# A change to a kernel

A Trainium2 kernel in raw Bass. Each change is traced through the code before it is run; then its result is given, and at the end why.

## The inputs

From the reference program:

~~~python
D_MODEL = 1024
BATCH = 1
SEQ = 256
DEPTH = 2
DEC_BATCH = 8
DEC_SEQ = 8
PAST_LEN = 256
PAGE_SIZE = 128
N_MIXERS = 2
N_ATTN_LAYERS = (DEPTH + 1) // 2
N_RET_LAYERS = DEPTH // 2
ATTN_HEADS = 16
ATTN_HEAD_DIM = 64
ATTN_WIDTH = ATTN_HEADS * ATTN_HEAD_DIM
IDX_HEADS = 8
IDX_DIM = 64
IDX_TOPK_MAX = 256
Q_BLOCK = 128
ROPE_THETA = 10000.0
ATTN_IN = 3 * ATTN_WIDTH + IDX_HEADS * IDX_DIM + IDX_DIM + IDX_HEADS
RET_HEADS = 4
RET_QK_DIM = D_MODEL // RET_HEADS
RET_V_DIM = 2 * D_MODEL // RET_HEADS
RET_CHUNK = 128
RET_IN = 2 * RET_HEADS * RET_QK_DIM + 2 * RET_HEADS * RET_V_DIM
N_EXPERTS = 16
N_GROUPS = 4
EXPERTS_PER_GROUP = N_EXPERTS // N_GROUPS
TOPK_EXPERTS = 2
EXPERT_DIM = D_MODEL // 2
DEEPNORM_ALPHA = (2 * DEPTH) ** 0.25
DEEPNORM_BETA = (8 * DEPTH) ** -0.25
LN_EPS = 1e-5
kernel_name = "hybrid_dsa_retention_moe_step"
F32 = jnp.float32
_drawn_inputs = setup_inputs
def setup_inputs(seed: int = 0) -> dict:
    key = jax.random.key(seed)
    ks = jax.random.split(key, 24)
    n_pages = PAST_LEN // PAGE_SIZE
    used = DEC_BATCH * n_pages
    pool = used + used // 4
    def nrm(k, shape, scale):
        return jax.random.normal(k, shape, F32) * scale
    return {
        'x_prompt': nrm(ks[0], (BATCH, SEQ, D_MODEL), 1.0),
        'x_sample': nrm(ks[1], (DEC_BATCH, DEC_SEQ, D_MODEL), 1.0),
        'cache_k': nrm(ks[2], (N_ATTN_LAYERS, pool, PAGE_SIZE, ATTN_HEADS, ATTN_HEAD_DIM), 1.0),
        'cache_v': nrm(ks[3], (N_ATTN_LAYERS, pool, PAGE_SIZE, ATTN_HEADS, ATTN_HEAD_DIM), 1.0),
        'cache_idx_k': nrm(ks[4], (N_ATTN_LAYERS, pool, PAGE_SIZE, IDX_DIM), 1.0),
        'state_ret': nrm(ks[5], (N_RET_LAYERS, DEC_BATCH, RET_HEADS, RET_QK_DIM, RET_V_DIM), 0.3),
        'page_table': jax.random.permutation(ks[6], pool)[:used].reshape(DEC_BATCH, n_pages).astype(jnp.int32),
        'w_in_attn': nrm(ks[7], (N_ATTN_LAYERS, D_MODEL, ATTN_IN), D_MODEL ** -0.5),
        'w_out_attn': nrm(ks[8], (N_ATTN_LAYERS, ATTN_WIDTH, D_MODEL), ATTN_WIDTH ** -0.5 * DEEPNORM_BETA),
        'w_in_ret': nrm(ks[9], (N_RET_LAYERS, D_MODEL, RET_IN), D_MODEL ** -0.5),
        'ret_norm_gain': 1.0 + nrm(ks[10], (N_RET_LAYERS, RET_HEADS * RET_V_DIM), 0.02),
        'w_out_ret': nrm(ks[11], (N_RET_LAYERS, RET_HEADS * RET_V_DIM, D_MODEL), (RET_HEADS * RET_V_DIM) ** -0.5 * DEEPNORM_BETA),
        'w_router': nrm(ks[12], (D_MODEL, N_EXPERTS), D_MODEL ** -0.5),
        'b_router': nrm(ks[13], (N_EXPERTS,), 0.01),
        'w_exp_gate': nrm(ks[14], (DEPTH, N_EXPERTS, D_MODEL, EXPERT_DIM), D_MODEL ** -0.5),
        'w_exp_up': nrm(ks[15], (DEPTH, N_EXPERTS, D_MODEL, EXPERT_DIM), D_MODEL ** -0.5),
        'w_exp_down': nrm(ks[16], (DEPTH, N_EXPERTS, EXPERT_DIM, D_MODEL), EXPERT_DIM ** -0.5 * DEEPNORM_BETA),
        'ln_gain': 1.0 + nrm(ks[17], (DEPTH, 2, D_MODEL), 0.02),
        'ln_bias': nrm(ks[18], (DEPTH, 2, D_MODEL), 0.02),
    }
def setup_inputs(seed=0):
    import zlib
    import numpy as np
    out = dict(_drawn_inputs(seed))
    spreads = {}
    factors = {'ret_norm_gain': 5.353}
    for name, (base, spread) in spreads.items():
        noise = np.random.default_rng([zlib.crc32(name.encode()), seed]).standard_normal(out[name].shape)
        drawn = base * np.exp(spread * noise) if base else spread * noise
        out[name] = __import__('jax').numpy.asarray(drawn.astype(out[name].dtype))
    for name, factor in factors.items():
        out[name] = (out[name] * factor).astype(out[name].dtype)
    return out
~~~

## The kernel

This version passes the check below. Parts that the changes do not touch are left out, as marked.

~~~python
from contextlib import ExitStack
import numpy as np
import concourse.bass as bass
from concourse import mybir
ALU = mybir.AluOpType
ACT = mybir.ActivationFunctionType
AX = mybir.AxisListType.X
F32 = mybir.dt.float32
F32R = mybir.dt.float32r
I32 = mybir.dt.int32
D = 1024
KC = D // 128
PROMPT, NSEQ, DSEQ = 256, 8, 8
SAMPLE = NSEQ * DSEQ
TOK = PROMPT + SAMPLE
# ... lines 16 to 21 left out
RH, RQ, RV = 4, 256, 512
NE, NGRP, EPG, ED = 16, 4, 4, 512
# ... lines 24 to 30 left out
IN_ORDER = (6, 7, 0, 1, 2, 3, 4, 5)
# ... lines 32 to 37 left out
def plan_slots():
    place, before, high, high_before, held = {}, {}, {}, {}, {}
    def load(key, s):
        place[key], before[key], held[s] = s, held.get(s), key
    def rounded(key, s):
        high[key], high_before[key], held[s] = s, held.get(s), key
# ... lines 44 to 52 left out
    for s, where in enumerate((1, 2, 0, 5, 4, 3, 1, 2)):
# ... lines 54 to 68 left out
    for n, where, copy_at in ((0, 0, 2), (1, 1, 3), (2, 5, 4), (3, 0, 2)):
# ... lines 70 to 74 left out
PLACE, BEFORE, HIGH, HIGH_BEFORE = plan_slots()
PARTED = [("in", u) for u in IN_ORDER] + [("rin", n) for n in range(12)] + [("rout", n) for n in range(4)]
WIDE = 256 + 2 * SAMPLE
LOW_X = KC * WIDE
# ... lines 79 to 88 left out
def last_product(unit):
    kind, u = unit
    if kind in ("moe0", "moe1"):
        p, what = u // 6, u % 6 // 2
        return (("gate", "up", "down")[what], int(kind[3]), p) + ((1,) if what == 2 else ())
    return {"in": ("in", IN_ORDER.index(u) if kind == "in" else 0, 2), "cache": ("pv_s", u), "out": ("proj", 0, 1, u),
# ... lines 95 to 101 stand in the diff
NTH = {tile: i for i, tile in enumerate(sum(IN_TILES, []))}
def turned_at(n, t):
    return {0: [], 2: [(0, t)], 3: [(1, t), (2, t)], 7: []}.get(n, [(n - 1, t)])
def attended(n):
    return n % 2, n // 2
def psum_uses():
    count, use = [0] * 8, {}
    def take(key, bank):
        use[key] = (bank, count[bank])
        count[bank] += 1
# ... lines 112 to 186 left out
    for n in range(8):
        for t in range(3):
# ... lines 189 to 197 stand in the diff
        take(("rstate", h, 1), 2)
        take(("ro", h, 0), 3)
        take(("ro", h, 1), 4)
    take(("sinner",), 1)
    take(("so", 0), 6)
# ... lines 203 to 218 stand in the diff
        for t in range(3):
# ... lines 220 to 223 left out
USE = psum_uses()
COMMON = {"ident": 128, "tri": 128, "iota": TOK, "first16": NE, "first4": NGRP, "valid": 3}
# ... lines 226 to 232 stand in the diff
    pos = pos.reshape(3, 128)
    def rope(d):
        inv = f(10000.0) ** (-np.arange(0, d, 2, dtype=f) / f(d))
# ... lines 236 to 240 left out
    c = {"ident": np.eye(128), "tri": (i[:, None] < i[None, :]), "iota": np.tile(np.arange(TOK) + 1, (128, 1)),
         "first16": np.tile(NE - np.arange(NE), (128, 1)), "first4": np.tile(NGRP - np.arange(NGRP), (128, 1)),
# ... lines 243 to 257 left out
    lg = np.log(1.0 - 2.0 ** (-5.0 - np.arange(RH)))
    ks = 1.0 / 16.0
# ... lines 260 to 265 left out
    sd[:64] = np.where((d8 >= 0) & inseq, np.exp(d8 * lg[None, :, None]) * ks, 0)
    c["sdecay"] = sd.reshape(128, -1)
    qd = np.exp((np.arange(DSEQ) + 1)[None, None, :] * lg[:, None, None]).repeat(2, 1)
# ... lines 269 to 276 stand in the diff
def nth(key, p):
    if isinstance(p, int):
        return USE[key(p)]
    (b, n1), (_, n2) = USE[key(1)], USE[key(2)]
# ... lines 281 to 285 left out
    (b, n1), (_, n2) = USE[key(1)], USE[key(2)]
# ... lines 287 to 296 left out
        self.eng, self.sem, self.n = eng, sem, 0
# ... lines 298 to 301 left out
def build(nc, A, O):
    with ExitStack() as ctx:
        def sb(name, width, dt=F32, rows=128):
            return ctx.enter_context(nc.sbuf_tensor(name, [rows, width], dt))
        def sem(name):
            return ctx.enter_context(nc.semaphore(name))
# ... lines 308 to 314 left out
        def single(a):
            return bass.AP(as_parts[a.tensor.name][:, :].tensor, a.offset, [list(d) for d in a.ap])
# ... lines 317 to 327 left out
        ARENA = 22030
        narrow = nc.alloc_sbuf_tensor_at("narrow_parts", [128, KC * W_KW], F32R, offset=-(-nc.sbuf_base // 32) * 32)
        arena = sb_with_parts("arena", ARENA)
        bank = [ctx.enter_context(nc.psum_tensor(f"bank{b}", [128, 512], F32)) for b in range(8)]
        X = Xt[:, :].rearrange("p (t d) -> p t d", t=3)
        XT = XTt[:, :].rearrange("p (c t) -> p c t", c=KC)
# ... lines 334 to 338 left out
        def slot(s):
            return ring[:, s * SLOT:(s + 1) * SLOT]
        XLOW = slot(3)[:, 0:LOW_X].rearrange("p (c t) -> p c t", c=KC)
        at = [0]
        def part(width, start=None):
            if start is not None:
                at[0] = start
            a = arena[:, at[0]:at[0] + width]
            at[0] += width
            assert at[0] <= ARENA, at[0]
            return a
# ... lines 350 to 362 left out
        here = at[0]
# ... lines 364 to 368 left out
        here = at[0]
# ... lines 370 to 407 left out
        RC = columns(part(sum(RET_C.values()), 0), RET_C)
# ... lines 409 to 411 left out
        kt = kt_flat.rearrange("p (t h d) -> p t h d", t=3, h=RH)
        rqT = part(KC * TOK).rearrange("p (c t) -> p c t", c=KC)
# ... lines 414 to 420 left out
        kd = part(D).rearrange("p (h d) -> p h d", h=RH)
        st_out = part(1024).rearrange("p (b n) -> p b n", b=2)
        here = at[0]
# ... lines 424 to 426 left out
        SG = [arena[:, 512:1024], arena[:, at[0] - 512:at[0]]]
# ... lines 428 to 434 stand in the diff
        state_stored = [[sem(f"state_stored{s}_{half}") for half in range(2)] for s in range(NSEQ)]
# ... lines 436 to 445 left out
        r_ready, rk_ready = sem("r_ready"), sem("rk_ready")
# ... lines 447 to 457 left out
        over = [{e: sem(f"over_{e}{L}") for e in ("gate", "up", "down", "pe", "act", "dve")} for L in range(2)]
# ... lines 459 to 465 stand in the diff
        extra_landed = [sem("extra_landed0"), sem("extra_landed1")]
        ys_high, oht_ready = sem("ys_high"), sem("oht_ready")
        half_ready, silu_ready = sem("half_ready"), sem("silu_ready")
        NIN = len(IN_ORDER)
        block = ctx.enter_context(nc.Block())
        NPAIR = NE // 2
        def wait_full(eng, *key):
            b, n = USE[key]
            eng.wait_ge(bank_full[b], n + 1)
            return bank[b]
        def wait_emptied(eng, *key):
            b, n = USE[key]
            eng.wait_ge(bank_free[b], n + 1)
# ... lines 479 to 497 left out
        def weights(key):
            at = LOW_X if key == ("in", 7) else 0
            return slot(PLACE[key])[:, at:at + KC * width_of(key)].rearrange("p (k n) -> p k n", k=KC)
        def rounded(key):
            if key == ("in", 7):
                return narrow[:, :].rearrange("p (k n) -> p k n", k=KC)
            return single(slot(HIGH[key]).rearrange("p (k n) -> p k n", k=KC))
        def wait_landed(eng, key):
            eng.wait_ge(landed[PLACE[key]], LANDED[key])
        def wait_let_go(eng, key):
            if key and key[0] == "state":
                for half in range(2):
                    eng.wait_ge(state_stored[key[1]][half], 16)
            elif key and key[0] == "rout" and key[1] % 2 == 0:
                eng.wait_ge(rout_used, key[1] // 2 + 1)
# ... lines 513 to 524 stand in the diff
            if t < 2:
                cols = slice(t * 128, t * 128 + 128)
# ... lines 527 to 530 left out
        def high_part(act, d):
            key = PARTED[d]
            if d:
                wait_landed(act, key)
            wait_let_go(act, HIGH_BEFORE[key])
            for i, k in enumerate(first_lines() if d == 0 else [slice(0, KC)]):
# ... lines 537 to 545 stand in the diff
        def overflow_any(eng, L):
            eng.wait_ge(most_ready, L + 1)
            return eng.value_load(most[0:1, L:L + 1], min_val=0, max_val=TOK) > SLOTS
# ... lines 549 to 597 left out
        def _(sp):
# ... lines 599 to 601 left out
            for kind, u in STREAM:
# ... lines 603 to 612 left out
                where = PLACE[kind, u]
# ... lines 614 to 639 left out
        def _(pool):
# ... lines 641 to 676 left out
            pool.dma_start(arena[:, 0:sum(RET_C.values())], A["c_ret"]).then_inc(ret_c_in, 16)
            pool.dma_start(gain, A["ret_norm_gain"][0].rearrange("(c p) -> p c", p=128), allow_slow_non_contiguous=True).then_inc(gain_in, 16)
            def store_state(s):
                for half in range(2):
                    wait_emptied(pool, "update", s, 4 * half + 3)
                    pool.dma_start(state_rows(O["state_s"], s, half),
                                   weights(("state", s))[:, 4 * half:4 * half + 4, :]).then_inc(state_stored[s][half], 16)
            def store_prompt_state(h):
                for c in range(2):
# ... lines 686 to 697 stand in the diff
            pool.wait_ge(x_ready, 18)
# ... lines 699 to 704 left out
            for b in range(2):
                pool.wait_ge(sto_stored[b], RH * 16)
            for s in range(NSEQ):
                for half in range(2):
                    pool.wait_ge(state_stored[s][half], 16)
            pool.wait_ge(y_stored, 3 * 16)
        def wait_expert_landed(eng, L, j, p, parity, half):
            if j >= 2:
                eng.wait_ge(landed[j], p * 16 + LANDED[f"moe{L}", j])
            elif parity:
                eng.wait_ge(extra_landed[j], half * 16 + (NPAIR // 2 * L + 1) * 16)
            else:
                eng.wait_ge(landed[j], half * 16 + LANDED[f"moe{L}", j])
        def before_overflow(key, L):
            keys = list(USE)
            return keys.index(key) <= keys.index(("scatter", L, NPAIR - 1, 5))
        def experts_pe(pe, L, fill, full):
# ... lines 722 to 754 left out
            def scatter(q, key_p, tiles=range(6)):
                for j in tiles:
# ... lines 757 to 760 left out
                    to, half = single(OHT[:, t * 128:t * 128 + r]), slice(h * 512, (h + 1) * 512)
# ... lines 762 to 876 left out
        def _(pe):
            def fill(key):
                b, n = USE[key]
                if n:
                    pe.wait_ge(bank_free[b], n)
                return bank[b]
            def full(key):
                return bank_full[USE[key][0]]
# ... lines 885 to 901 left out
            def route(L):
                def tile(t):
# ... lines 904 to 907 left out
                    for k in range(KC):
                        if k % 4 == 0:
                            wait_emptied(pe, f"x{2 * L + 1}", t, k // 4)
                        last = pe.matmul(ps[0:r, t * NE:(t + 1) * NE], XT[:, k, t * 128:t * 128 + r], wrt[:, k * NE:(k + 1) * NE],
                                         start=(k == 0), stop=(k == KC - 1))
# ... lines 913 to 919 stand in the diff
                        lines(k // 2)
                    if len(w) == 1:
                        pairs = [(0, 0)]
                    else:
                        pairs = [(0, 0), (0, 1), (1, 0)] if t < 2 else [(1, 0), (1, 1)]
# ... lines 925 to 930 stand in the diff
                            for j in range(2):
                                last = pe.matmul(ps[64 * j:64 * j + 64, 0:256], x(t, a, k), w[c][:, k, 256 * j:256 * j + 256], **at)
                return last
            def parts(key):
                return [rounded(key), single(weights(key))]
            def x_parts(t, part, k):
# ... lines 937 to 960 left out
            def prompt_index(qt, cc):
# ... lines 962 to 967 left out
                for j in range(2):
                    for par in range(2):
                        own = slice(64 * par, 64 * par + 64)
# ... lines 971 to 977 left out
            def together(t):
                keys, ps = PARTED[1:3], [fill(("in", n, t)) for n in (1, 2)]
                pairs = [(0, 0), (0, 1), (1, 0)] if t < 2 else [(1, 0), (1, 1)]
# ... lines 981 to 987 left out
            for tiles in IN_TILES:
# ... lines 989 to 992 left out
                lines = None
                if n == 0:
                    wait_emptied(pe, "x0", t, 1)
                    wait_emptied(pe, "x0", t, 0)
                    if t == 0:
                        lines = lambda i: pe.wait_ge(first_low_ready, i + 1)
# ... lines 999 to 1023 left out
            def scores(n):
# ... lines 1025 to 1027 left out
                for par in range(2):
                    own = slice(64 * par, 64 * par + 64)
# ... lines 1030 to 1064 left out
            for s in range(NSEQ + 1):
# ... lines 1066 to 1083 left out
                if s < NSEQ:
# ... lines 1085 to 1091 left out
                    for i in range(2):
                        for g in range(4):
                            c, own = 2 * g + i, slice(32 * g, 32 * g + 32)
# ... lines 1095 to 1140 left out
            for n in range(8):
                pe.wait_ge(low_ready, NIN + n)
                for t in range(3):
# ... lines 1144 to 1148 left out
                    if 0 < n <= 4:
# ... lines 1150 to 1156 left out
                        last.then_inc(full(("rturn", i, t)), 1)
            for t in range(3):
                for n in range(4):
                    wait_emptied(pe, "rturn", n, t)
                for n in range(4, 8):
                    wait_emptied(pe, "rin", n, t)
# ... lines 1163 to 1168 left out
            so = [fill(("so", g)) for g in range(2)]
            def state(s):
# ... lines 1171 to 1196 stand in the diff
                    pe.matmul(ps[:, 0:256], rkT[:, 2 * h + c, 0:128], rqT[:, 2 * h + c, 0:256], start=(c == 0), stop=(c == 1))
                for c in range(2):
                    last = pe.matmul(ps[:, 256:384], rkT[:, 2 * h + c, 128:256], rqT[:, 2 * h + c, 128:256], start=(c == 0), stop=(c == 1))
                last.then_inc(full(("inner", h)), 1)
                if h == 0:
                    pe.wait_ge(kd_ready, 1)
# ... lines 1203 to 1208 left out
                ps = fill(("ro", h, 0))
                pe.matmul(ps[:, :], inn[:, 0:128], v[:, 0, h, :], start=True, stop=True).then_inc(full(("ro", h, 0)), 1)
                ps = fill(("ro", h, 1))
# ... lines 1212 to 1220 stand in the diff
                else:
                    pe.wait_ge(sample_go, n + 1)
                ps = fill(("oturn", n, t))
                r = ROWS[t]
                for c in range(4):
                    last = pe.transpose(ps[:, c * 128:c * 128 + r], v[0:r, t, n, c * 128:(c + 1) * 128], ident[0:r, 0:r])
# ... lines 1227 to 1240 stand in the diff
                    turn_o(*TURNS_O[i])
            for t in range(3):
                turn_o(2, t)
            for u in range(2):
                banks = [fill(("proj", 1, t, u)) for t in range(3)]
                for kh in range(2):
# ... lines 1247 to 1253 stand in the diff
                        return single((rlow[c // 4][:, c % 4, :] if part else roT[:, c, :])[:, t * 128:t * 128 + 128])
# ... lines 1255 to 1257 left out
                    for t in TILES:
                        last = project(banks[t], t, gated, parts(("rout", 2 * u + kh)), start=(kh == 0), stop=(kh == 1),
                                       lines=first_turned if u == kh == 1 and t == TILES[-1] else None)
# ... lines 1261 to 1332 left out
        def _(act):
            step = Chain(act, act_step)
            def copy(out, in_):
                return act.activation(out, in_, ACT.Copy)
# ... lines 1337 to 1439 left out
            for s in range(NSEQ + 1):
                if s < NSEQ:
# ... lines 1442 to 1444 left out
                    for j in range(3):
                        ps = wait_full(act, "kturn", s, j)
                        copy(KT[:, 2 * j:2 * j + 2, 0:PAST], ps[:, :].rearrange("p (c k) -> p c k", c=2)).then_inc(freed(("kturn", s, j)), 1)
                if s:
# ... lines 1449 to 1451 left out
                    copy(PT[0:64, b % 2, 256:384], ps[0:64, 256:384]).then_inc(freed(("pturn_s", b)), 1)
# ... lines 1453 to 1462 left out
            turned("x1", TILES[2:], rounded=False)
            experts_act(act, 0, round_x)
# ... lines 1465 to 1472 stand in the diff
                    k = 3 * n + t
# ... lines 1474 to 1477 left out
                    else:
                        staged(("rin", n, t), t, v[:, t, n - 4, :])
                    if 0 < n <= 4:
                        i, r = n - 1, ROWS[t]
# ... lines 1482 to 1502 stand in the diff
                        act.wait_ge(sto_stored[c], 16 * h)
                    copy(st_out[:, c, :], ps[:, :]).then_inc(freed(("rstate", h, c)), 1)
# ... lines 1505 to 1509 left out
            def sample_outputs():
                deviation(RH + 1)
                for g in range(2):
                    for h in range(RH):
                        ps = bank[USE["so", g][0]]
                        o = 32 * h
                        last = act.activation(v[32 * g:32 * g + 32, 2, h, :], ps[o:o + 32, :], ACT.Identity,
                                              bias=rst[o:o + 32, g, 16:17], scale=rst[o:o + 32, g, 15:16])
                    last.then_inc(freed(("so", g)), 1)
            def gate(n, t):
                key = ("rin", 8 + n, t)
                ps = wait_full(act, *key)
                if t < 2:
                    k = 2 * n + t
                    if k >= 2:
                        act.wait_ge(go_ready, k - 1)
# ... lines 1526 to 1532 stand in the diff
                cols, high = gated_places(n, t)
                copy(single(high), rlow[n][:, :, cols]).then_inc(ro_high, 1)
            wait_emptied(act, "sinner")
            head(0)
# ... lines 1537 to 1545 stand in the diff
            gate(3, 1)
# ... lines 1547 to 1552 stand in the diff
            for i in range(6, 12):
# ... lines 1554 to 1566 left out
        def bass_step(a, start, count, stride, width):
            part, _ = a.ap[0], a.ap[1]
# ... lines 1569 to 1731 left out
        def _(dve):
# ... lines 1733 to 1750 left out
            def fold(count, key, out, width=512):
                dve.wait_ge(half_ready, count)
                ps, out = bank[USE[key][0]], out[0:64, 0:width]
                dve.tensor_tensor(out, out, ps[64:128, 0:width], ALU.add).then_inc(freed(key), 1)
# ... lines 1755 to 1943 left out
            def norm(L, k):
                j = 2 * L + k
                order = range(3) if k else TILES
                def summed(t, u):
                    r = ROWS[t]
                    ps = wait_full(dve, "proj", L, t, u)
                    parts = [(u * 512, 512, 0)] if t < 2 or L else [(u * 512, 256, 0), (u * 512 + 256, 256, 64)]
# ... lines 1951 to 2014 left out
            for n in range(4):
                low_part(dve, NIN + n + 1)
                for t in range(3):
# ... lines 2018 to 2020 left out
                    wait_emptied(dve, "rin", n, t)
                    if k == 0:
                        dve.wait_ge(ret_c_in, 16)
                    if k >= 1:
                        dve.wait_ge(rk_ready, k)
                    if n < 2:
                        if k >= 2:
                            wait_full(dve, "rturn", (k - 2) // 3, (k - 2) % 3)
# ... lines 2029 to 2033 left out
            fold(NIN + 5, ("rin", 4, 2), v[:, 2, 0, :])
            for t in range(2):
                for n in (2, 3):
# ... lines 2037 to 2071 stand in the diff
                if s < NSEQ - 1:
                    keys_of(s + 1)
# ... lines 2074 to 2076 left out
            def scales(count):
                dve.wait_ge(rstd, count)
                step(dve.reciprocal(rst[:, 0:2, 15:16], rst[:, 0:2, 14:15]))
                dve.scalar_tensor_tensor(out=rst[:, 0:2, 16:17], in0=rst[:, 0:2, 12:13], scalar=-1.0, in1=rst[:, 0:2, 15:16],
                                         op0=ALU.mult, op1=ALU.mult).then_inc(rnmr, 1)
            def head(h):
                ps = wait_full(dve, "inner", h)
                dve.tensor_tensor(inn[:, 0:256], ps[:, 0:256], RC["decay"][:, h * 256:(h + 1) * 256], ALU.mult)
# ... lines 2085 to 2091 stand in the diff
                moments_of(1, wait_full(dve, "ro", h, 1)).then_inc(rvar, 1)
                scales(h + 1)
            def sample_outputs():
                for t in range(2):
                    wait_emptied(dve, "ro", RH - 1, t)
                step(moments_of(0, wait_full(dve, "so", 0)))
                moments_of(1, wait_full(dve, "so", 1)).then_inc(rvar, 1)
                scales(RH + 1)
            def gate(n, t):
                wait_emptied(dve, "rin", 8 + n, t)
                wait_emptied(dve, "ro", n, t)
                dve.tensor_tensor(v[:, t, n, :], v[:, t, n, :], SG[t], ALU.mult).then_inc(go_ready, 1)
            def half(n):
                dve.wait_ge(half_ready, NIN + 8 + n + 1)
                key = ("rin", 8 + n, 2)
                dve.tensor_tensor(sample_gate(n), sample_gate(n), bank[USE[key][0]][64:128, :], ALU.add).then_inc(freed(key), 1)
            def sample_gated(n):
                if n == 0:
                    for g in range(2):
                        wait_emptied(dve, "so", g)
                dve.wait_ge(silu_ready, n + 1)
                dve.tensor_tensor(v[0:64, 2, n, :], v[0:64, 2, n, :], sample_gate(n), ALU.mult).then_inc(sample_go, 1)
                dve.wait_ge(sample_go, n + 1)
            def gained(n, t):
# ... lines 2116 to 2118 left out
                if n == 2 and t == 0:
                    for c in range(2):
                        dve.wait_ge(sto_stored[c], 16 * RH)
                dve.tensor_tensor(rlow[n][:, :, cols], ps[:, :].rearrange("p (c t) -> p c t", c=4)[:, :, 0:r],
                                  gain[:, 4 * n:4 * n + 4].unsqueeze(2).to_broadcast([128, 4, r]), ALU.mult).then_inc(freed(("oturn", n, t)), 1)
            def gated_low(i):
                n, t = TURNS_O[i]
                dve.wait_ge(ro_high, i + 1)
                cols, high = gated_places(n, t)
# ... lines 2128 to 2144 stand in the diff
                gained(*TURNS_O[i])
            gate(3, 0)
# ... lines 2147 to 2194 left out
~~~

## The check

Each version is built for the chip and then run in the instruction-level simulator with its race detector on. The run must end, and the outputs must be finite and agree with the reference within bounds. A version can fail by a data race, a semaphore race, a deadlock, NaN or inf, wrong values, a read of memory that it has not written, or a refusal by the build. The simulator fills memory that was never written with NaN and refuses most reads of bytes that still belong to an earlier tile.

## Change 1, to the kernel above

~~~diff
--- before.py
+++ after.py
@@ -95,7 +95,8 @@
             "rin": ("rin", u, 2), "rout": ("proj", 1, 1, u // 2)}[kind]
 TILES = (0, 2, 1)
 RANK = [TILES.index(t) for t in range(3)]
-STATES = [(0, 1), (2, 3, 4), (5, 6, 7)]
+CARRIED = {(0, 0): 0, (0, 1): 1, (1, 0): 2, (1, 1): 3, (2, 0): 4, (2, 1): 5, (2, 2): 6, (3, 0): 7}
+UPDATE_BANKS = ((5, 2, 1, 3), (5, 2, 4, 3), (5, 4, 3, 0))
 TURNS_O = [(0, 0), (0, 1), (1, 0), (1, 1), (0, 2), (1, 2)] + [(n, t) for n in (2, 3) for t in range(3)]
 INDEX_AT = {(3, 2): [(0, 0)], (4, 0): [(0, 1)], (4, 1): [(1, 0)], (4, 2): [(1, 1)]}
 IN_TILES = [[(0, t)] for t in range(3)] + [[(1, t), (2, t)] for t in range(3)] + [[(n, t)] for n in range(3, 8) for t in range(3)]
@@ -189,9 +190,6 @@
             take(("rin", n, t), (3 * n + t) % 4)
             if 0 < n <= 4:
                 take(("rturn", n - 1, t), 4 + (3 * n + t) % 2)
-    def state(s, last=False):
-        for j in range(8):
-            take(("update", s, j), ((5, 0, 1, 2) if last else (3, 4, 5, 2))[j % 4])
     def head(h):
         take(("inner", h), 0)
         take(("rstate", h, 0), 1)
@@ -203,16 +201,13 @@
     take(("so", 1), 7)
     head(0)
     for n in range(4):
-        take(("rin", 8 + n, 0), 0)
+        for t in range(3):
+            take(("rin", 8 + n, t), t)
+            if (n, t) in CARRIED:
+                for j in range(8):
+                    take(("update", CARRIED[n, t], j), UPDATE_BANKS[t][j % 4])
         if n < 3:
-            state(STATES[n][0])
-        take(("rin", 8 + n, 1), 1)
-        take(("rin", 8 + n, 2), 2)
-        if n < 3:
-            state(STATES[n][1])
             head(n + 1)
-            for i in STATES[n][2:]:
-                state(i, True)
     for i, (n, t) in enumerate(TURNS_O):
         take(("oturn", n, t), (5, 3, 4)[i % 3] if i < 4 else (6, 7, 3)[i % 3])
     for u in range(2):
@@ -226,7 +221,7 @@
 ATTN_C = {"rope": 3 * 2 * 32, "causal": 512, "scausal": KEYS, "rep": 128, "ofseq": NSEQ,
           "wsel": NSEQ * 64, "hrep": 128, "hsel": 4}
 RET_C = {"rrope": 3 * 2 * 128, "sdecay": RH * 64, "decay": RH * 256, "qdecay": 2 * RH * DSEQ,
-         "kdecay": 2 * RH, "ksel": NSEQ * RH}
+         "kdecay": 2 * RH, "k8": RH, "kmask": 4}
 def constants():
     f = np.float32
     pos = np.concatenate([np.arange(PROMPT), PAST + np.arange(SAMPLE) % DSEQ, np.zeros(64, int)])
@@ -269,8 +264,8 @@
     c["qdecay"] = np.tile(qd.reshape(1, -1), (128, 1))
     kd = 255 - i[:, None, None] - 128 * np.arange(2)[None, :, None]
     c["kdecay"] = (np.exp(kd * lg[None, None, :]) * ks).reshape(128, -1)
-    k8 = np.exp((DSEQ - 1 - i % DSEQ)[:, None, None] * lg[None, None, :]) * ks
-    c["ksel"] = np.where((i[:, None] % SAMPLE // DSEQ == np.arange(NSEQ)[None, :])[:, :, None], k8, 0).reshape(128, -1)
+    c["k8"] = np.exp((DSEQ - 1 - i % DSEQ)[:, None] * lg[None, :]) * ks
+    c["kmask"] = i[:, None] % 32 // DSEQ == np.arange(4)[None, :]
     pack = lambda names: np.concatenate([np.asarray(c[n], f).reshape(128, names[n]) for n in names], 1)
     return pack(COMMON), pack(ATTN_C), pack(RET_C)
 GAMMA8 = [float(np.exp(DSEQ * np.log(1.0 - 2.0 ** (-5.0 - h)))) for h in range(RH)]
@@ -428,7 +423,10 @@
         rlow = [kt_flat[:, n * 4 * WIDE:(n + 1) * 4 * WIDE] for n in range(2)]
         rlow += [arena[:, at_kd:at_kd + 4 * WIDE], arena[:, here + 1024:here + 1024 + 4 * WIDE]]
         rlow = [a.rearrange("p (c t) -> p c t", c=4) for a in rlow]
-        QM = part(RH * 2 * NSEQ * 32, here).rearrange("p (x s t) -> p x s t", x=RH * 2, s=NSEQ)
+        QM = part(RH * 2 * 4 * 32, here).rearrange("p (x s t) -> p x s t", x=RH * 2, s=4)
+        eighths = lambda a: a.rearrange("p (c q) -> p c q", c=KC)
+        stacked_v = [eighths(single(a)) for a in (part(512), part(512), arena[:, 0:512])] + [single(XT[:, :, PROMPT:TOK])]
+        stacked_k = [kt[:, 2], slot(3)[:, LOW_X:LOW_X + D].rearrange("p (h d) -> p h d", h=RH)]
         bank_full = [sem(f"bank_full{b}") for b in range(8)]
         bank_free = [sem(f"bank_free{b}") for b in range(8)]
         landed = [sem(f"landed{i}") for i in range(NRING)]
@@ -459,7 +457,10 @@
         sto_stored = [sem("sto_stored0"), sem("sto_stored1")]
         rvar, rstd, rnmr, o_ready = sem("rvar"), sem("rstd"), sem("rnmr"), sem("o_ready")
         qm_ready, kd_ready, go_ready = sem("qm_ready"), sem("kd_ready"), sem("go_ready")
-        twice_ready, sample_go = sem("twice_ready"), sem("sample_go")
+        sample_go = sem("sample_go")
+        k_scaled, k_high, k_low = sem("k_scaled"), sem("k_high"), sem("k_low")
+        v_high, v_low = sem("v_high"), sem("v_low")
+        gate_high, gate_low = sem("gate_high"), sem("gate_low")
         high_ready, low_ready, first_low_ready, x_high = (sem("high_ready"), sem("low_ready"), sem("first_low_ready"),
                                                           sem("x_high"))
         ro_high, ro_ready, rout_used = sem("ro_high"), sem("ro_ready"), sem("rout_used")
@@ -513,12 +514,11 @@
             elif key:
                 wait_full(eng, *last_product(key))
         def sample_gate(n):
-            if n % 2:
-                return arena[32 * n - 32:32 * n + 32, 0:512]
             return v[64:128, 2, n, :]
         def update_of(j):
-            h, c = 2 * (j // 4) + j % 2, j // 2 % 2
-            return h, c, slice(64 * (j % 2), 64 * (j % 2) + 64)
+            return 2 * (j // 4) + j % 2, j // 2 % 2
+        def stack_rows(half):
+            return slice(32 * half, 32 * half + 32), slice(32 - 32 * half, 64 - 32 * half), slice(64, 96)
         def state_rows(states, s, half):
             return states[s, 2 * half:2 * half + 2].rearrange("h (c p) n -> p (h c) n", p=128)
         def gated_places(n, t):
@@ -537,9 +537,21 @@
                 if d == 0:
                     act.wait_ge(first_in[i], 16)
                 act.activation(rounded(key)[:, k], weights(key)[:, k], ACT.Copy).then_inc(high_ready, 1)
+        def high_half(act, n, half):
+            key, k = ("rin", n), slice(4 * half, 4 * half + 4)
+            if half == 0:
+                wait_landed(act, key)
+                wait_let_go(act, HIGH_BEFORE[key])
+            act.activation(rounded(key)[:, k], weights(key)[:, k], ACT.Copy).then_inc(gate_high, 1)
+        def low_half(dve, n, half):
+            key, k = ("rin", n), slice(4 * half, 4 * half + 4)
+            dve.wait_ge(gate_high, 2 * (n - 9) + half + 1)
+            dve.tensor_tensor(single(weights(key)[:, k]), weights(key)[:, k], rounded(key)[:, k], ALU.subtract).then_inc(gate_low, 1)
+        def whole_parts(d):
+            return d - (3 if d >= NIN + 12 else 0)
         def low_part(dve, d):
             key = PARTED[d]
-            dve.wait_ge(high_ready, d + KC // 2)
+            dve.wait_ge(high_ready, whole_parts(d) + KC // 2)
             dve.tensor_tensor(single(weights(key)), weights(key), rounded(key), ALU.subtract).then_inc(low_ready, 1)
         def expert_slot(j):
             return slot(j).rearrange("p (k n) -> p k n", k=KC if j < 4 else 4)
@@ -686,12 +698,12 @@
                     wait_emptied(pool, "rstate", h, c)
                     pool.dma_start(O["state_p"][h, c * 128:(c + 1) * 128, :], st_out[:, c, :]).then_inc(sto_stored[c], 16)
             store_prompt_state(0)
-            for n in range(3):
-                store_state(STATES[n][0])
-                store_state(STATES[n][1])
-                store_prompt_state(n + 1)
-                for s in STATES[n][2:]:
-                    store_state(s)
+            for n in range(4):
+                for t in range(3):
+                    if (n, t) in CARRIED:
+                        store_state(CARRIED[n, t])
+                if n < 3:
+                    store_prompt_state(n + 1)
             pool.wait_ge(go_ready, 8)
             pool.wait_ge(sample_go, 4)
             ln_load(2)
@@ -913,7 +925,7 @@
                     if t == TILES[-1]:
                         last.then_inc(full(("router", L)), 1)
                 return tile
-            def project(ps, t, x, w, width=512, start=True, stop=True, lines=None, of=(0, 1)):
+            def project(ps, t, x, w, width=512, start=True, stop=True, lines=None, of=(0, 1), between=None):
                 r = ROWS[t]
                 for k in range(KC):
                     if k % 2 == 0 and lines:
@@ -925,6 +937,8 @@
                         pairs = [(a, c) for a, c in pairs if c in of]
                     for i, (a, c) in enumerate(pairs):
                         at = dict(start=(start and k == i == 0), stop=(stop and k == KC - 1 and i == len(pairs) - 1))
+                        if between and i == len(pairs) - 1:
+                            between(k)
                         if t < 2 or len(w) == 2:
                             last = pe.matmul(ps[:, 0:width], x(t, a, k), w[c][:, k, 0:width], **at)
                         else:
@@ -1171,26 +1185,28 @@
                 g = s // 4
                 if s == 0:
                     wait_emptied(pe, "sinner")
-                    pe.wait_ge(qm_ready, 1)
                 if s % 4 == 0:
+                    pe.wait_ge(qm_ready, g + 1)
                     for h in range(RH):
                         pe.matmul(so[g][32 * h:32 * h + 32, :], innS[0:64, h, 32 * g:32 * g + 32], v[0:64, 2, h, :], start=True, stop=False)
                 wait_landed(pe, ("state", s))
                 st = weights(("state", s))
                 for c in range(2):
                     for h in range(RH):
-                        last = pe.matmul(so[g][32 * h:32 * h + 32, :], QM[:, 2 * h + c, s, :], st[:, 2 * h + c, :],
+                        last = pe.matmul(so[g][32 * h:32 * h + 32, :], QM[:, 2 * h + c, s % 4, :], st[:, 2 * h + c, :],
                                          start=False, stop=(s % 4 == 3 and c == 1))
                 if s % 4 == 3:
                     last.then_inc(full(("so", g)), 1)
-                if s == 0:
-                    pe.wait_ge(twice_ready, 3)
-                pe.wait_ge(kd_ready, s + 2)
-                for j in range(8):
-                    h, c, own = update_of(j)
-                    ps = fill(("update", s, j))
-                    pe.matmul(ps[:, :], kd[own, h, c * 128:(c + 1) * 128], v[own, 2, h, :],
-                              start=True, stop=True).then_inc(full(("update", s, j)), 1)
+            def update(s, j):
+                if j == 0:
+                    if s % 4 == 0:
+                        pe.wait_ge(v_high, 8 * (s // 4 + 1))
+                        pe.wait_ge(v_low, 4 * (s // 4 + 1))
+                    pe.wait_ge(kd_ready, s + 2)
+                h, c = update_of(j)
+                ps = fill(("update", s, j))
+                pe.matmul(eighths(ps[:, :]), single(kd[0:96, h, c * 128:(c + 1) * 128]), stacked_v[h][0:96],
+                          start=True, stop=True).then_inc(full(("update", s, j)), 1)
             def head(h):
                 ps = fill(("inner", h))
                 for c in range(2):
@@ -1212,9 +1228,16 @@
                 pe.matmul(ps[:, :], inn[:, 128:256], v[:, 0, h, :], start=True, stop=False)
                 pe.matmul(ps[:, :], inn[:, 256:384], v[:, 1, h, :], start=False, stop=True).then_inc(full(("ro", h, 1)), 1)
             def gate(n, t):
-                if t == 0:
-                    pe.wait_ge(low_ready, NIN + 8 + n)
-                project(fill(("rin", 8 + n, t)), t, x_parts, parts(("rin", 8 + n))).then_inc(full(("rin", 8 + n, t)), 1)
+                s = CARRIED.get((n, t))
+                if s is not None:
+                    state(s)
+                if n == t == 0:
+                    pe.wait_ge(low_ready, NIN + 8)
+                def half_landed(i):
+                    if i % 2 == 0:
+                        pe.wait_ge(gate_low, 2 * (n - 1) + i // 2 + 1)
+                project(fill(("rin", 8 + n, t)), t, x_parts, parts(("rin", 8 + n)), lines=half_landed if n and t == 0 else None,
+                        between=None if s is None else lambda j: update(s, j)).then_inc(full(("rin", 8 + n, t)), 1)
             def turn_o(n, t):
                 if t < 2:
                     pe.wait_ge(go_ready, 2 * n + t + 1)
@@ -1227,14 +1250,9 @@
                 last.then_inc(full(("oturn", n, t)), 1)
             head(0)
             for n in range(3):
-                gate(n, 0)
-                state(STATES[n][0])
-                gate(n, 1)
-                gate(n, 2)
-                state(STATES[n][1])
+                for t in range(3):
+                    gate(n, t)
                 head(n + 1)
-                for s in STATES[n][2:]:
-                    state(s)
             for t in range(3):
                 gate(3, t)
                 for i in (2 * t, 2 * t + 1):
@@ -1247,7 +1265,7 @@
                     if u == 0 and kh == 1:
                         for t in range(3):
                             turn_o(3, t)
-                    pe.wait_ge(low_ready, NIN + 12 + 2 * u + kh)
+                    pe.wait_ge(low_ready, whole_parts(NIN + 12 + 2 * u + kh))
                     pe.wait_ge(ro_ready, 6 * (kh + 1))
                     def gated(t, part, k):
                         c = KC * kh + k
@@ -1465,8 +1483,24 @@
             high_part(act, NIN)
             norm_act(act, 1, range(3))
             turned("x2")
-            def twice(x):
-                copy(x[64:128], x[0:64]).then_inc(twice_ready, 1)
+            def keys_high():
+                own, other, _ = stack_rows(1)
+                keys, b = kt[:, 2], stacked_k[1]
+                act.wait_ge(k_scaled, 1)
+                copy(single(b[own]), keys[own]).then_inc(k_high, 1)
+                copy(single(b[other]), keys[own]).then_inc(k_high, 1)
+                own, other, _ = stack_rows(0)
+                copy(single(kd[own]), keys[own]).then_inc(k_high, 1)
+                act.wait_ge(k_low, 1)
+                act.wait_ge(k_high, 3)
+                copy(single(keys[other]), keys[own]).then_inc(k_high, 1)
+                act.wait_ge(k_low, 2)
+                act.wait_ge(k_high, 4)
+                copy(single(keys[own]), keys[own]).then_inc(k_high, 1)
+            def values_high(half, h):
+                own, _, last = stack_rows(half)
+                for rows in (own, last):
+                    copy(stacked_v[h][rows], eighths(v[own, 2, h, :])).then_inc(v_high, 1)
             for n in range(8):
                 high_part(act, NIN + n + 1)
                 for t in range(3):
@@ -1482,21 +1516,22 @@
                         ps = wait_full(act, "rturn", i, t)
                         dst = (rqT if i < 2 else rkT)[:, 4 * (i % 2):4 * (i % 2) + 4, t * 128:t * 128 + r]
                         copy(dst, ps[:, :].rearrange("p (c t) -> p c t", c=4)[:, :, 0:r]).then_inc(freed(("rturn", i, t)), 1)
-                if n == 4:
-                    act.wait_ge(rk_ready, 12)
-                    twice(kt[:, 2, :, :])
+                if n > 4:
+                    wait_emptied(act, "rin", n - 1, 2)
+                    values_high(0, n - 5)
                 if n == 6:
-                    wait_emptied(act, "rin", 5, 2)
-                    twice(v[:, 2, 1, :])
+                    keys_high()
             wait_emptied(act, "rin", 7, 2)
-            twice(v[:, 2, 3, :])
+            values_high(0, 3)
             def deviation(count):
                 act.wait_ge(rvar, count)
                 act.activation(rst[:, 0:2, 14:15], rst[:, 0:2, 13:14], ACT.Sqrt, bias=epst[:, 0:1]).then_inc(rstd, 1)
                 act.wait_ge(rnmr, count)
             def head(h):
                 if h:
-                    high_part(act, NIN + 8 + h)
+                    for half in range(2):
+                        high_half(act, 8 + h, half)
+                    sample_silu(h - 1)
                 for c in range(2):
                     ps = wait_full(act, "rstate", h, c)
                     if h:
@@ -1526,7 +1561,8 @@
                     act.activation(SG[t], ps[:, :], ACT.Silu).then_inc(freed(key), 1)
                     return
                 copy(sample_gate(n), ps[0:64, :]).then_inc(half_ready, 1)
-                wait_emptied(act, *key)
+            def sample_silu(n):
+                wait_emptied(act, "rin", 8 + n, 2)
                 act.activation(sample_gate(n), sample_gate(n), ACT.Silu).then_inc(silu_ready, 1)
             def round_gated(n, t):
                 wait_emptied(act, "oturn", n, t)
@@ -1537,9 +1573,13 @@
             for n in range(3):
                 for t in range(3):
                     gate(n, t)
+                    if (n, t) == (1, 1):
+                        wait_full(act, "update", 3, 7)
+                        for h in range(RH):
+                            values_high(1, h)
                 head(n + 1)
+            sample_outputs()
             high_part(act, NIN + 12)
-            sample_outputs()
             gate(3, 0)
             for i in (0, 1):
                 round_gated(*TURNS_O[i])
@@ -1547,6 +1587,7 @@
             for i in (2, 3):
                 round_gated(*TURNS_O[i])
             gate(3, 2)
+            sample_silu(3)
             for i in (4, 5):
                 round_gated(*TURNS_O[i])
             high_part(act, NIN + 13)
@@ -2037,35 +2078,54 @@
                     wait_full(dve, "rturn", n, t)
             kp = kt[:, 0:2].rearrange("p t h d -> p (t h) d")
             dve.tensor_tensor(kp, kp, RC["kdecay"].unsqueeze(2).to_broadcast([128, 2 * RH, RQ]), ALU.mult).then_inc(kd_ready, 1)
+            def masked_queries(g):
+                for s in range(4):
+                    q0 = PROMPT + 32 * g + 8 * s
+                    last = dve.tensor_tensor(QM[:, :, s, 8 * s:8 * s + 8], rqT[:, :, q0:q0 + 8],
+                                             RC["qdecay"].rearrange("p (x q) -> p x q", x=2 * RH), ALU.mult)
+                last.then_inc(qm_ready, 1)
+            def values_low(half, h):
+                own, other, _ = stack_rows(half)
+                dve.wait_ge(v_high, 8 * half + 2 * h + 1)
+                dve.tensor_tensor(stacked_v[h][other], eighths(v[own, 2, h, :]), stacked_v[h][own], ALU.subtract).then_inc(v_low, 1)
             low_part(dve, NIN + 6)
+            for n in range(4):
+                wait_full(dve, "rturn", n, 2)
             for n in range(2):
-                wait_full(dve, "rturn", n, 2)
                 wait_emptied(dve, "rturn", n, 2)
             dve.wait_ge(rk_ready, 12)
+            keys = kt[0:64, 2]
+            dve.tensor_tensor(keys, keys, RC["k8"][0:64].unsqueeze(2).to_broadcast([64, RH, RQ]), ALU.mult).then_inc(k_scaled, 1)
             step(dve.memset(QM, 0.0))
-            decay = RC["qdecay"].rearrange("p (x q) -> p x q", x=2 * RH)
-            for s in range(NSEQ):
-                last = dve.tensor_tensor(QM[:, :, s, 8 * (s % 4):8 * (s % 4) + 8], rqT[:, :, PROMPT + 8 * s:PROMPT + 8 * s + 8],
-                                         decay, ALU.mult)
-            last.then_inc(qm_ready, 1)
-            for n in (5, 6, 7):
-                if n > 5:
-                    low_part(dve, NIN + n + 1)
-                fold(NIN + n + 1, ("rin", n, 2), v[:, 2, n - 4, :])
+            masked_queries(0)
+            values_low(0, 0)
+            fold(NIN + 6, ("rin", 5, 2), v[:, 2, 1, :])
+            low_part(dve, NIN + 7)
+            values_low(0, 1)
+            fold(NIN + 7, ("rin", 6, 2), v[:, 2, 2, :])
+            for half in (1, 0):
+                own, _, last = stack_rows(half)
+                dve.wait_ge(k_high, 3 - 2 * half)
+                dve.tensor_tensor(single(stacked_k[half][last]), kt[own, 2], single(stacked_k[1][own] if half else kd[own]),
+                                  ALU.subtract).then_inc(k_low, 1)
+            low_part(dve, NIN + 8)
+            values_low(0, 2)
+            fold(NIN + 8, ("rin", 7, 2), v[:, 2, 3, :])
             ps = wait_full(dve, "sinner")
             dve.tensor_tensor(innS[0:64].rearrange("p h i -> p (h i)"), ps[0:64, 0:256], RC["sdecay"][0:64, :], ALU.mult)\
                .then_inc(freed(("sinner",)), 1)
-            ksel = RC["ksel"].rearrange("p (s h) -> p s h", s=NSEQ)
             def keys_of(s):
                 if s == 0:
-                    dve.wait_ge(twice_ready, 1)
+                    dve.wait_ge(k_high, 5)
+                    dve.wait_ge(k_low, 2)
                 else:
                     wait_full(dve, "update", s - 1, 7)
-                dve.tensor_tensor(kd, kt[:, 2], ksel[:, s, :].unsqueeze(2).to_broadcast([128, RH, RQ]), ALU.mult).then_inc(kd_ready, 1)
-            def state(s):
+                dve.tensor_scalar(single(kd[0:96]), stacked_k[s // 4][0:96], RC["kmask"][0:96, s % 4:s % 4 + 1], None,
+                                  ALU.mult).then_inc(kd_ready, 1)
+            def updated(s, js=range(8)):
                 st = weights(("state", s))
-                for j in range(8):
-                    h, c, _ = update_of(j)
+                for j in js:
+                    h, c = update_of(j)
                     ps = wait_full(dve, "update", s, j)
                     dve.scalar_tensor_tensor(out=st[:, 2 * h + c, :], in0=st[:, 2 * h + c, :], scalar=GAMMA8[h], in1=ps[:, :],
                                              op0=ALU.mult, op1=ALU.add).then_inc(freed(("update", s, j)), 1)
@@ -2085,7 +2145,8 @@
                 dve.tensor_tensor(inn[:, 256:384], ps[:, 256:384], RC["decay"][:, h * 256:h * 256 + 128], ALU.mult)\
                    .then_inc(freed(("inner", h)), 1)
                 if h:
-                    low_part(dve, NIN + 8 + h)
+                    for i in range(2):
+                        low_half(dve, 8 + h, i)
                     for t in range(2):
                         wait_emptied(dve, "ro", h - 1, t)
                 step(moments_of(0, wait_full(dve, "ro", h, 0)))
@@ -2128,17 +2189,24 @@
                 dve.tensor_tensor(single(rlow[n][:, :, cols]), rlow[n][:, :, cols], single(high),
                                   ALU.subtract).then_inc(ro_ready, 1)
             keys_of(0)
+            values_low(0, 3)
             head(0)
             for n in range(3):
-                gate(n, 0)
-                state(STATES[n][0])
-                gate(n, 1)
+                for t in range(3):
+                    if (n, t) in CARRIED:
+                        updated(CARRIED[n, t])
+                    if t < 2:
+                        gate(n, t)
+                    if (n, t) == (1, 1):
+                        for h in range(RH):
+                            values_low(1, h)
+                        wait_full(dve, "so", 0)
+                        masked_queries(1)
                 half(n)
-                state(STATES[n][1])
                 head(n + 1)
-                for s in STATES[n][2:]:
-                    state(s)
+            updated(7, range(4))
             sample_outputs()
+            updated(7, range(4, 8))
             low_part(dve, NIN + 12)
             dve.wait_ge(gain_in, 16)
             for i in (0, 1):
~~~

### Trace

1. Hunks in order.
- `CARRIED`, `UPDATE_BANKS` replace `STATES`; each state is tied to a gate tile, and `psum_uses` takes update banks after `rin 8+n,t`.
- `ksel` becomes `k8` (4) and `kmask` (4).
- QM falls from 2048 to 1024 words. `stacked_v` is two parts of 512, `arena[:, 0:512]` and XT's sample columns; `stacked_k` is `kt[:, 2]` and slot 3's tail.
- New semaphores: `k_scaled`, `k_high`, `k_low`, `v_high`, `v_low`, `gate_high`, `gate_low`. `twice_ready` goes.
- `sample_gate` always uses `v[64:128, 2, n]`; `update_of` returns two values; `high_half`, `low_half`, `whole_parts` are new.
- Pool stores in the new order. PE: `between`, `update`, `gate`. ACT: `keys_high`, `values_high`, `sample_silu`. DVE: `masked_queries`, `values_low`, `keys_of`, `updated`.

2. Is the stacked product right? Half 0 has own 0:32, other 32:64, last 64:96. Values hold high, low, high; keys hold high, high, low. The K=96 sum is kh·vh + kh·vl + kl·vh. Half 1 swaps own and other, and both stacks swap alike. `kmask` tests `i % 32 // 8 == s % 4`, so row 64+9 gives sequence 1, as row 9 does. `k8` depends on `i % 8` and is applied once to rows 0:64. The arithmetic holds.

3. `keys_high` against `k_low`. ACT copies keys[32:64] into slot 3 rows 32:64 and 0:32 (k_high 1, 2), then keys[0:32] into kd[0:32] (3). DVE for half 1 waits `3 - 2*half` = 1 and subtracts from keys[32:64], k_low 1. Only then does ACT overwrite keys[32:64] (4). DVE for half 0 waits 3, reads keys[0:32] and kd[0:32], writes kt[64:96, 2], k_low 2. ACT waits k_low 2 and rounds keys[0:32] in place (5). `keys_of(0)` waits 5 and 2 before reading all 96 rows and overwriting kd. Every row of the stack is written. Each subtraction has both SBUF inputs starting in one quadrant.

4. Is kt[:, 2] still wanted unscaled? The transposes of keys are rturn 2 and 3; DVE now waits `wait_full(dve, "rturn", n, 2)` for n up to 3 and `rk_ready` 12 before `k_scaled`. Nothing reads it early.

5. Values, first pass. ACT at n=5 waits rin 4,2 emptied (DVE's fold), then writes stacked_v[0] rows 0:32 and 64:96, v_high 1, 2. DVE waits 2h+1 = 1 and writes rows 32:64. For h=3 the waits are rin 7,2 emptied, then v_high 7; update(0,0) waits v_high 8 and v_low 4. Second half: ACT waits `wait_full(act, "update", 3, 7)`, DVE has done so in `updated(3)`; waits are 8+2h+1, and update(4,0) needs 16 and 8. Rereading and overwriting are ordered.

6. Placement. Old QM spanned here..here+2048; new QM plus two stacks spans the same, so SG[1] meets nothing new. stacked_v[0] is written by ACT, at n=5, but rin 4,2's fold follows DVE's rope work and ACT itself has drained rturn 0 and 1. rlow[3] at here+1024 is written only after an oturn 3, which PE issues after update 7. `arena[:, 0:512]` is inside rrope (768 words); values_high(0, 2) waits for a fold issued after every rope use. sdecay lies at 768, untouched. SG[0] at 512:1024 starts after `wait_emptied(act, "sinner")`.

7. XT's sample columns: could a gate's tile 2 read them? `pairs` for t=2 is `[(1, 0), (1, 1)]`, part 1 only, and WIDE leaves 2*SAMPLE columns in XLOW for high and low together. The body of `x_parts` is left out; the printed widths agree with XLOW. Slot 3's tail is 3072..4096, beyond LOW_X = 3072; the next load there must outlast XLOW, whose last reader rin 11,2 follows update 7.

8. QM reuse. State 3's last matmul signals so 0; DVE waits it and `masked_queries(1)` rewrites the same diagonal places, so the zeros stay valid. State 4 waits `qm_ready` 2. `step(memset)` precedes the first writes.

9. Counts. high_ready is 4 from d=0 plus one per whole part. d=NIN+12 now waits NIN+9+4: parts 1..NIN+8 plus this one, exact. low_ready for the same is NIN+9, and PE waits `whole_parts(NIN+12)` = NIN+9. gate_high for n=9 is 1, 2; for n=11, 5, 6. PE's lines(0) waits 2(n-1)+1 and lines(2), at k=4, one more; halves cover k 0..3 and 4..7.

10. PSUM. Gate(0,0): rin bank 0, updates 5,2,1,3,5,2,1,3. Update(0,4) needs bank 5 emptied by `updated(0)`, which DVE runs before its `gate(0, 0)`; no circle with rin 8,0, full only after update(0,7). Gate(0,1): rin bank 1, updates 5,2,4,3. Gate(2,2): rin bank 2, updates 5,4,3,0; bank 0's rin 10,0 was drained by ACT earlier. Head(3) then takes 0. Updates go to other banks than the open rin and so groups, so start=True clears no live group's bits.

11. Last trip. Gate(3,0) issues state 7, then updates. DVE does `updated(7, range(4))`, which frees the banks of j=4..7, then `sample_outputs`, which needs so 1 (already signalled) and ACT. ACT runs `sample_outputs` right after head(3), before `high_part(NIN + 12)`. No cycle, even if that part waits for state 7's store.

12. kd: update s waits kd_ready s+2; keys_of(s+1) waits update(s,7) full. s=0: 2; s=3: 5; s=7: 9, all met by one DVE increment each.

13. Slots: plan_slots is unchanged, while states 0, 1, 2, 3, 6 are wanted before a gate they followed. Would a state's slot be held by that gate's weights? Those lines are left out. Before head(1), head(2) and head(3), the finished sets {0,1}, {0..3}, {0..6} are the same as before, so high copies wait on nothing newly late. No printed line shows a cycle.

14. Gates of samples. `sample_gate(1)` now shares v rows 64:128, which no update reads any more. ACT copies, DVE `half` adds, `sample_silu(n)` waits rin 8+n,2 emptied inside head(n+1) (for n=3, after gate(3, 2)), after DVE's half(n), which needs only half_ready. `sample_gated` reads quadrants 0 and 2, but is followed by its own `sample_go` wait, which closes the hang the Trainium skill's VectorE page describes.

15. Operands: lhsT [96,128] and moving [96,8,64], both through `single` and written through it; output 512 fp32 in one bank; the mask scalar is [96,1]. ACT moves between partition bases are at 0, 32, 64. Legal.

16. Weighing: no fault is found. The riskiest new access is the rewriting of stacked_v for half 1, closed by `wait_full(act, "update", 3, 7)`. The remaining doubt is the unseen slot plan against the earlier states, which would be a deadlock, and x_parts. The forecast is a pass.

Verdict before the run: it passes the check (chance of passing: 77 in 100).

### Result

The version read memory that it had not written, or went out of bounds.

~~~text
RuntimeError: Attempt to read data for sbuf tensor arena (id: 21) accessed memory that's potentially conflicting with
  - arena_parts_53 (line 308, 
~~~

## Trying a fix

The message, cut after "(line 308, ", reports a read through `arena` of bytes that conflict with `arena_parts_53`, likely the float32r view that `single` addresses. `keys_high` writes `single(keys[own])` and `single(keys[other])`, rows 0:64 of `kt[:, 2]`; the `k_low` subtraction writes rows 64:96 through `single(stacked_k[half][last])`. `keys_of(0)` waits `k_high` 5 and `k_low` 2, then the new `tensor_scalar` reads `stacked_k[0][0:96]` through plain `arena`. The waits order the accesses; the tensor named by the read is wrong. For s of 4 and up the same operand reads slot 3's stack plainly, although `single` wrote it too. The read must go through `single`. Wrapping the list itself would take away the plain `kt[:, 2]` view and make the existing `single(stacked_k[...])` calls nest, so the operand is wrapped.

~~~diff
--- before.py
+++ after.py
@@ -2121,5 +2121,5 @@
                 else:
                     wait_full(dve, "update", s - 1, 7)
-                dve.tensor_scalar(single(kd[0:96]), stacked_k[s // 4][0:96], RC["kmask"][0:96, s % 4:s % 4 + 1], None,
+                dve.tensor_scalar(single(kd[0:96]), single(stacked_k[s // 4][0:96]), RC["kmask"][0:96, s % 4:s % 4 + 1], None,
                                   ALU.mult).then_inc(kd_ready, 1)
             def updated(s, js=range(8)):
~~~

All 96 rows of both key stacks are written through `single`, so one wrapped operand mends states 0 to 3 and 4 to 7. `low_part` already reads float32r operands on this engine, and multiplying by 0 or 1 keeps the rounded values. No wait, count or address moves. The remaining risk is a later fault that this stop hid: the left-out slot plan, the reuse of `XT`, or a race in the new gate order. A pass is likelier than not. Chance of passing: 76 in 100.

The patched version passed the check.

The run confirms the operand name as the refusal's cause; no chip ran the patched version. The patch only quiets the check: the program's addresses, waits and arithmetic stay, and no overlap is given up. That the parts view is float32r and starts where `arena` does, and that `kt` lies in `arena`, are guesses at left-out lines. "would take away the plain `kt[:, 2]` view" is false: `keys_high` takes `kt[:, 2]` from `kt` directly.

## Why change 1 failed

The rule comes from the message and the stated check: for most reads, bytes last written under one tensor's name must be read under that name. Before the change no overlaid name came in on the path of these keys: `twice` copied `kt[:, 2]` plainly, `keys_of` read it plainly, and `kd` was written and read plainly. On a chip the wrapped operand has the same start address and steps, and semaphores order the accesses, so by the code only the checker objects (not run).

The trace in hindsight. Step 3 stopped short: "Every row of the stack is written" is true and settled who wrote the bytes and when, but not under which name. Step 15 then said of the matmul operands "both through `single` and written through it", true for `kd` and `stacked_v`, and never set the `tensor_scalar` input beside them. It was assumed that a plain view and its `single` view are interchangeable for a reader.

The printed code shows the difference. `stacked_v` is built from `single(...)` views, while `stacked_k = [kt[:, 2], slot(3)[...]]` is built from plain ones, and each write to it that `keys_of` later reads adds `single` at the call. The subtractions in the `k_low` loop are sound by contrast: `kt[own, 2]` is read plain while its rows still hold the plain result of the `k8` multiply.

The counts in steps 9 and 12 and the set comparison in step 13 hold. The doubt about the slot plan in step 16 did not come true: the patched version passed without a change there. Step 16 also chose the wrong access as the riskiest: the rewriting of `stacked_v` passed as it stood, and the read that needed the patch was the one in `keys_of`.

To carry over. Where a change stages operands in bytes covered by two tensors, such as `arena` and its parts view, list for each read of those bytes, new or old, the name of the last write to what it covers, not only its semaphore, and compare it with the name used by the read.
